# A change to a kernel

A Trainium2 kernel in Tile. Each change is traced through the code before it is run; then its result is given, and at the end why.

## The inputs

From the reference program:

~~~python
D_MODEL = 1024
BATCH = 1
SEQ = 512
DEPTH = 1
ROPE_THETA = 10000.0
NORM_EPS = 1e-6
GN_EPS = 1e-5
RET_HEADS = 4
RET_DK = 64
RET_DV = 128
RET_CHUNK = 128
NSA_HEADS = 8
NSA_KV_HEADS = 2
NSA_DK = 64
NSA_GROUP = NSA_HEADS // NSA_KV_HEADS
CMP_BLOCK = 32
CMP_STRIDE = 16
CMP_HID = 256
SLC_BLOCK = 64
SLC_TOPK = 16
SLC_LOCAL = 2
WINDOW = 512
NSA_QBLOCK = 128
SEL_BIG = 1e9
NEG = -1e30
D_RET = RET_HEADS * RET_DV
D_NSA = NSA_HEADS * NSA_DK
D_MIX = D_RET + D_NSA
RET_QK = RET_HEADS * RET_DK
NSA_KV = NSA_KV_HEADS * NSA_DK
NSA_GATES = 3 * NSA_HEADS
SPLITS = [RET_QK, RET_QK, D_RET, D_RET, D_NSA] + [NSA_KV] * 6 + [NSA_GATES]
IN_COLS = sum(SPLITS)
D_FF = 2816
CONV_WIDTH = 3
kernel_name = 'hybrid_retention_nsa_convffn_sandwich'
_drawn_inputs = setup_inputs
def setup_inputs(seed: int = 0) -> dict:
    key = jax.random.key(seed)
    ks = jax.random.split(key, 20)
    L = DEPTH
    def nrm(k, shape, scale):
        return jax.random.normal(k, shape, jnp.float32) * scale
    def gain(k, shape):
        return 1.0 + 0.02 * jax.random.normal(k, shape, jnp.float32)
    return {
        'x': nrm(ks[0], (BATCH, SEQ, D_MODEL), 1.0),
        'norm_mix_pre': gain(ks[1], (L, D_MODEL)),
        'w_in': nrm(ks[2], (L, D_MODEL, IN_COLS), D_MODEL ** -0.5),
        'ret_gn_w': gain(ks[3], (L, D_RET)),
        'cmp_k_pos': nrm(ks[4], (L, CMP_BLOCK, NSA_DK), 0.02),
        'cmp_k_w1': nrm(ks[5], (L, CMP_BLOCK * NSA_DK, CMP_HID), (CMP_BLOCK * NSA_DK) ** -0.5),
        'cmp_k_w2': nrm(ks[6], (L, CMP_HID, NSA_DK), CMP_HID ** -0.5),
        'cmp_v_pos': nrm(ks[7], (L, CMP_BLOCK, NSA_DK), 0.02),
        'cmp_v_w1': nrm(ks[8], (L, CMP_BLOCK * NSA_DK, CMP_HID), (CMP_BLOCK * NSA_DK) ** -0.5),
        'cmp_v_w2': nrm(ks[9], (L, CMP_HID, NSA_DK), CMP_HID ** -0.5),
        'w_out': nrm(ks[10], (L, D_MIX, D_MODEL), D_MIX ** -0.5),
        'norm_mix_post': gain(ks[11], (L, D_MODEL)),
        'norm_ffn_pre': gain(ks[12], (L, D_MODEL)),
        'ffn_w_up': nrm(ks[13], (L, D_MODEL, 2 * D_FF), D_MODEL ** -0.5),
        'ffn_conv': nrm(ks[14], (L, CONV_WIDTH, 2 * D_FF), CONV_WIDTH ** -0.5),
        'ffn_w_down': nrm(ks[15], (L, D_FF, D_MODEL), D_FF ** -0.5),
        'norm_ffn_post': gain(ks[16], (L, D_MODEL)),
    }
def setup_inputs(seed=0):
    import zlib
    import numpy as np
    out = dict(_drawn_inputs(seed))
    spreads = {}
    factors = {'ret_gn_w': 3.929,
     'cmp_k_pos': 64.0,
     'cmp_v_pos': 6.579,
     'norm_mix_post': 3.439,
     'norm_ffn_pre': 3.483,
     'norm_ffn_post': 17.482}
    for name, (base, spread) in spreads.items():
        noise = np.random.default_rng([zlib.crc32(name.encode()), seed]).standard_normal(out[name].shape)
        drawn = base * np.exp(spread * noise) if base else spread * noise
        out[name] = __import__('jax').numpy.asarray(drawn.astype(out[name].dtype))
    for name, factor in factors.items():
        out[name] = (out[name] * factor).astype(out[name].dtype)
    return out
~~~

## The kernel

This version passes the check below. Parts that the changes do not touch are left out, as marked.

~~~python
from contextlib import ExitStack
import numpy as np
import concourse.bacc as bacc
import concourse.bass as bass
import concourse.tile as tile
from concourse import mybir
F32 = mybir.dt.float32
F32R = mybir.dt.float32r
AF = mybir.ActivationFunctionType
ALU = mybir.AluOpType
AX = mybir.AxisListType
P = 128
NC = 32
D = 1024
S = 512
NT = 4
KT = 8
NF = 2816 // P
NEG = -1e30
RH = 4
GELU_C = 0.7978845608028654
ORDER = (1, 2, 3, 0)
FILL = (17.3, 16.1, 17.8, 15.1, 5)
SCALE = "ADP"
EAGER = 200.0
ENGS = (0, 1, 1, 0)
SLACK = 20.0
SLOPE = 0
def _rope_tables(pos, dim):
    inv = 1.0 / (10000.0 ** (np.arange(0, dim, 2, dtype=np.float32) / np.float32(dim)))
    ang = pos.astype(np.float32)[:, None] * inv.astype(np.float32)[None, :]
    c, s = np.cos(ang).astype(np.float32), np.sin(ang).astype(np.float32)
    return np.concatenate([c, c], 1), np.concatenate([-s, s], 1)
class _Pack:
    def __init__(self):
        self.parts, self.off, self.n = [], {}, 0
    def add(self, name, a):
        a = np.ascontiguousarray(a, dtype=np.float32).reshape(P, -1)
        self.off[name] = (self.n, a.shape[1])
        self.parts.append(a)
        self.n += a.shape[1]
    def array(self):
        return np.ascontiguousarray(np.concatenate(self.parts, 1))
def _constants():
# ... lines 45 to 53 left out
    pk.add("rmask", np.where(i[:, None] <= i[None, :], 1.0, 0.0))
    end = np.arange(32) * 16 + 31
    tok = np.arange(S).reshape(NT, P).T
    ok = end[None, None, :] <= tok[:, :, None]
    pk.add("cadd", np.where(ok, 0.0, NEG))
    pk.add("cmul", np.where(ok, 1.0, 0.0))
# ... lines 60 to 65 left out
    cc, cs = _rope_tables(np.tile(end, 4), 64)
    pk.add("hsel", np.equal(i[:, None] // 32, np.arange(4)[None, :]))
    pk.add("Cc", cc)
    pk.add("Sc", cs)
    return pk
def _layout(inp):
    f = lambda n: np.asarray(inp[n])
    x = f("x")[0]
    d = {"x": np.ascontiguousarray(x)}
    d["xT"] = np.ascontiguousarray(x.T.reshape(4, 2, P, S).transpose(0, 2, 1, 3))
    w = f("w_in")[0]
    o = np.cumsum([0, 256, 256, 512, 512, 512, 128, 128, 128, 128, 128, 128, 24])
    rq, rk, rv, rg, nq, kcm, vcm, ksl, vsl, kwn, vwn, ng = [w[:, o[i]:o[i + 1]] for i in range(12)]
    def kpack(m, n):
        k, c = m.shape
        return np.ascontiguousarray(m.reshape(k // (P * n), n, P, c).transpose(0, 2, 1, 3))
    for name, cols in (("w_rg", [rg]), ("w_k", [ksl, kwn, kcm, vcm]), ("w_v", [vsl, vwn, ng]),
                       ("w_nq", [nq]), ("w_rqk", [rq, rk]), ("w_rv", [rv])):
        d[name] = kpack(np.concatenate(cols, 1), 2)
    for kv in "kv":
        m = f(f"cmp_{kv}_w1")[0].reshape(2, 16, 64, 256).transpose(0, 2, 1, 3).reshape(P, 16, 256)
        d[f"w1{kv}"] = np.ascontiguousarray(m.reshape(P, 4, 4, 256).transpose(1, 0, 2, 3))
    wo = f("w_out")[0]
    ret = wo[:512]
    nsa = wo[512:].reshape(2, 2, 2, 64, D).transpose(0, 2, 1, 3, 4).reshape(512, D)
    wo = np.concatenate([nsa, ret], 0)
    d["wo0"] = kpack(wo[:, :512], 2)
    d["wo1"] = kpack(wo[:, 512:], 2)
    up = f("ffn_w_up")[0].reshape(KT, P, 2, NF, P)
    d["wup"] = np.ascontiguousarray(up.transpose(3, 2, 1, 0, 4))
    d["wdn"] = np.ascontiguousarray(f("ffn_w_down")[0].reshape(NF, P, 1, D))
    d["bcast"] = np.stack([f("norm_mix_post")[0], f("norm_ffn_pre")[0], f("norm_ffn_post")[0]], 0)
    d["gnw"] = np.ascontiguousarray(f("ret_gn_w"))
    d["nw"] = np.ascontiguousarray(f("norm_mix_pre")[0].reshape(KT, P).T)
    sm = _Pack()
    pos = np.stack([np.tile(f(f"cmp_{kv}_pos")[0].reshape(2, 16, 64).transpose(2, 0, 1), (2, 1, 1)) for kv in "kv"], 2)
    sm.add("pos", pos)
    sm.add("cw", f("ffn_conv")[0].reshape(3, 2 * NF, P).transpose(2, 1, 0))
    for kv in "kv":
        sm.add(f"w2{kv}", f(f"cmp_{kv}_w2")[0].reshape(2, P, 64).transpose(1, 0, 2))
    d["small"] = sm.array()
    cn = _constants()
    d["consts"] = cn.array()
    return d, sm.off, cn.off
PE, ACT, DVE, POOL, SP = "tensor", "scalar", "vector", "gpsimd", "sync"
WAIT = {PE: (0, 197, 197, 197, 100), ACT: (275, 34, 142, 195, 100), DVE: (210, 150, 127, 160, 100),
        POOL: (205, 61, 60, 95, 100), SP: (160, 160, 160, 160, 0)}
WAIT = {a: dict(zip((PE, ACT, DVE, POOL, SP), w)) for a, w in WAIT.items()}
HAM = 3413.0
OUTS = ("out", "accum_out", "ap")
def size(ap):
    return int(np.prod([n for _, n in ap.ap[1:]]))
class _Op:
    __slots__ = ("idx", "alts", "rank", "deps", "nwait", "users", "news", "tiles", "start", "end", "eng", "ready", "gelu", "floor", "load", "port", "late")
class _Plan:
    def __init__(self, nc):
        self.nc, self.ops, self.slots, self.hist, self.order_of = nc, [], {}, {}, {}
        self.rank, self.floor, self.late = 0, None, 0
    def engine(self, *names):
        plan = self
        class proxy:
            def __getattr__(self, method):
                return lambda *a, **k: plan.record(names, method, a, k)
        return proxy()
    def tile(self, pool, shape, dt, name, tag, bufs):
        t = pool.tile(shape, dt, name=name, tag=tag, bufs=bufs)
        self.slots[t.tensor.name] = (tag, bufs)
        return t
    @staticmethod
    def region(ap):
# ... lines 136 to 141 left out
        for st, n in ap.ap[1:]:
            if st:
                offs = (offs[:, None] + st * np.arange(n)[None, :]).reshape(-1)
        bits = np.zeros(int(offs.max()) + 1, np.uint8)
        bits[offs] = 1
        return parts, int.from_bytes(np.packbits(bits, bitorder="little").tobytes(), "little")
    def record(self, names, method, a, k):
        return self.add({n: (method, a, k) for n in names})
    def add(self, alts):
        op = _Op()
        method, a, k = next(iter(alts.values()))
        op.idx, op.rank = len(self.ops), (self.rank, len(self.ops))
        op.alts = {n: (*x, self.cost(n, *x)) for n, x in alts.items()}
        op.load, op.late = 0.0, self.late
        op.port = {n: self.shared(n, *x) for n, x in alts.items()}
        if PE in alts:
            op.load = size(a[1]) / (2.4 if method == "transpose" else 1.2)
        op.gelu = next((x for x in list(a) + list(k.values()) if x in (AF.Gelu_apprx_tanh, AF.Exp, AF.Tanh)), None)
        op.deps, op.users, op.news, op.tiles = {}, [], [], set()
        acc = [(x, i == 0 or n in OUTS) for i, (n, x) in enumerate([(str(i), x) for i, x in enumerate(a)] + list(k.items()))
               if isinstance(x, bass.AP)]
        for ap, w in acc:
            name = ap.tensor.name
            if name not in self.slots:
                continue
            op.tiles.add(name)
            if name not in self.hist:
                self.hist[name] = []
                op.news.append(name)
                self.order_of[name] = len(self.order_of)
            pm, fm = self.region(ap)
            psum = bass.MemoryType.PSUM in str(ap.space)
            keep = []
            for e in self.hist[name]:
                j, w2, pm2, fm2 = e
                hit = pm & pm2 and fm & fm2
                if hit and j != op.idx and (w or w2 or psum and self.ops[j].alts.keys() != alts.keys()):
                    op.deps[j] = op.deps.get(j, False) or (w2 and not w)
                if not (w and hit and not (pm2 & ~pm) and not (fm2 & ~fm)):
                    keep.append(e)
            keep.append((op.idx, w, pm, fm))
            self.hist[name] = keep
        op.floor = self.floor if any(x[0] == "dma_start" for x in alts.values()) else None
        self.ops.append(op)
        return op
    @staticmethod
    def shared(eng, method, a, k):
        if eng not in (DVE, POOL) or method in ("dma_start", "memset"):
            return False
        aps = [x for i, x in enumerate(a) if i] + [x for n, x in k.items() if n not in OUTS]
        n = sum(isinstance(x, bass.AP) and size(x) > 1 and bass.MemoryType.PSUM not in str(x.space) for x in aps)
        return n > (method not in ("tensor_copy", "tensor_scalar")) if eng == DVE else n > 0
    @staticmethod
    def cost(eng, method, a, k):
        aps = [x for x in list(a) + list(k.values()) if isinstance(x, bass.AP)]
        n = max(size(x) for x in aps[:2]) if len(aps) > 1 else size(aps[0])
        psum = any(bass.MemoryType.PSUM in str(x.space) for x in aps)
        ptr = [x for x in aps[1:] if size(x) == 1]
        if method == "dma_start":
            return 475.0 if eng == SP else 1000.0
        if method == "memset":
            return 60 + n / 2.0
        if eng == PE:
            if method == "transpose":
                return 2 * size(a[2]) / 2.4 + 3
            m, n = size(a[1]), size(a[2])
            if a[1].dtype == F32:
                return max(4 * n / 2.4, 2 * m / 1.2) + 4
            return n / 2.4 + 13.4
        if eng == ACT:
            return (52 if psum else 93) + 0.834 * n + 93 * len(ptr)
        if eng == DVE:
            if method == "reciprocal":
                return 60 + 8.4 * n
            if method in ("tensor_scalar", "tensor_copy") and not psum:
                return 62 + n / 1.92 + 65 * len(ptr)
            return 69 + n / 0.96 + (60 * len(ptr) if method == "scalar_tensor_tensor" else 0)
# ... lines 219 to 221 left out
    def schedule(self):
# ... lines 223 to 228 left out
        for op in ops:
            if op.floor is not None and op.floor.idx not in op.deps:
                op.deps[op.floor.idx] = False
            op.nwait = len(op.deps)
            op.ready = 560.0
            for j in op.deps:
                ops[j].users.append(op)
            for t in op.news:
                tag, bufs = self.slots[t]
                queue.setdefault(tag, []).append(t)
                free.setdefault(tag, [(0.0, SP)] * bufs)
        live = set()
        head = {tag: 0 for tag in queue}
        tend = {}
        clock = {PE: 0.0, ACT: 0.0, DVE: 0.0, POOL: 0.0, SP: 0.0}
        avail = {e: [] for e in clock}
        table, dma, begun = None, 0.0, 0.0
        port = {DVE: 0.0, POOL: 0.0}
        cold, window, busy = True, 0, 0.0
        order = []
        def release(op):
            for e in op.alts:
                avail[e].append(op)
# ... lines 252 to 254 left out
        def beside(op, e):
            return port[POOL if e == DVE else DVE] if op.port[e] else 0.0
# ... lines 257 to 269 left out
        while len(order) < len(ops):
            best = None
            for e, now in clock.items():
                pick, first = [], None
                for op in avail[e]:
# ... lines 275 to 281 left out
                    at = max(at, beside(op, e))
                    if len(op.alts) > 1 and any(
                            max(clock[x], op.ready, beside(op, x)) + op.alts[x][3] + EAGER < max(now, op.ready, beside(op, e)) + op.alts[e][3]
                            for x in op.alts if x != e):
                        continue
                    pick.append((at, op))
                    if first is None or at < first:
                        first = at
                if pick:
                    at, op = min((x for x in pick if x[0] <= first + SLACK), key=lambda x: x[1].rank)
                    if best is None or at < best[2]:
                        best = (e, op, at)
# ... lines 294 to 296 left out
            method, a, k, cost = op.alts[e]
            if e == ACT and op.gelu is not None:
                kind = op.gelu == AF.Gelu_apprx_tanh
                if table is not None and table != kind:
                    cost += 1283
                table = kind
            if e == PE:
                begun = at
                w = int(at / HAM)
                if w > window:
                    share = busy / HAM if w == window + 1 else 0.0
                    cold = share < 0.4 or (cold and share < 0.7)
                    window, busy = w, 0.0
                if cold:
                    cost = 2 * cost
                busy += min(cost, (w + 1) * HAM - at)
                if at + cost > (w + 1) * HAM:
                    share = busy / HAM
                    cold = share < 0.4 or (cold and share < 0.7)
                    window, busy = w + 1, at + cost - (w + 1) * HAM
            op.eng, op.start, op.end = e, at, at + cost
            if op.port[e]:
                port[e] = op.end
            clock[e] = op.end
            if method == "dma_start":
                nbytes = a[0].size() * 4 if callable(a[0].size) else a[0].size * 4
                dma = max(dma, op.end) + nbytes / (175.0 if "accum_op" in k else 350.0)
                op.end = dma + (2000 if e == SP else 4000) + op.late
            for x in op.alts:
                avail[x].remove(op)
            for t in op.tiles - live:
                tag = self.slots[t][0]
                free[tag].pop(0)
                head[tag] += 1
            live |= op.tiles
            for t in op.tiles:
                users[t] -= 1
                tend[t] = max(tend.get(t, (0.0, SP)), (op.end, e))
                if not users[t]:
                    tag = self.slots[t][0]
                    free[tag].append(tend[t])
                    free[tag].sort()
            for u in op.users:
                for x in u.alts:
                    u.ready = max(u.ready, clock[e] if u.floor is op else op.end + WAIT[e][x])
                u.nwait -= 1
                if not u.nwait:
# ... lines 344 to 347 left out
    def emit(self, tc):
        with tc.manual_schedule():
            for op in self.schedule():
                method, a, k, _ = op.alts[op.eng]
                i = getattr(getattr(self.nc, op.eng), method)(*a, **k)
                op.ready = i.ins.name
def _body(ctx, tc, io, out, soff, coff):
    nc = tc.nc
    cp = ctx.enter_context(tc.tile_pool(name="cp", bufs=1))
    st = ctx.enter_context(tc.tile_pool(name="st", bufs=4))
    gp = ctx.enter_context(tc.tile_pool(name="gp", bufs=1))
    pp = ctx.enter_context(tc.tile_pool(name="pp", bufs=1, space=bass.MemoryType.PSUM))
    plan = _Plan(nc)
    pe, act, dve, pool, sync = (plan.engine(e) for e in (PE, ACT, DVE, POOL, SP))
    dve_pool = plan.engine(DVE, POOL)
    engs = (dve, dve_pool, pool)
    W1E, ROPEK, ROPEQ, TCE = (engs[i] for i in ENGS)
    cnt = [0]
    def nm(s):
        cnt[0] += 1
        return f"{s}_{cnt[0]}"
    def s4(shape, dt=F32, n="s"):
        return plan.tile(gp, shape, dt, nm(n), "s4", 12)
    def av(shape, dt=F32, n="a"):
        return plan.tile(gp, shape, dt, nm(n), "av", 4)
    def vv(shape, dt=F32, n="v"):
        return plan.tile(gp, shape, dt, nm(n), "vv", 2)
    def k8(shape, dt=F32, n="k"):
        return plan.tile(gp, shape, dt, nm(n), "k8", 5)
    def s2(shape, dt=F32, n="t"):
        return plan.tile(gp, shape, dt, nm(n), "s2", 6)
    def f2(shape, dt=F32, n="t"):
        return plan.tile(gp, shape, dt, nm(n), "f2", 6)
    def pt(shape, dt=F32, n="P"):
        return plan.tile(gp, shape, dt, nm(n), "P", 8)
    def small(shape, dt=F32, n="ce"):
        return plan.tile(gp, shape, dt, nm(n), "ce", 4)
    def tiny(shape, n="y"):
        return plan.tile(gp, shape, F32, nm(n), "tiny", 16)
    def keep(shape, dt=F32, n="c"):
        n = nm(n)
        return plan.tile(cp, shape, dt, n, n, 1)
    def acc(n="acc"):
        return plan.tile(pp, [P, 512], F32, nm(n), "acc", 4)
    def mps(n="m"):
        return plan.tile(pp, [P, 512], F32, nm(n), "m", 3)
    def pvps(n="pv"):
        return plan.tile(pp, [P, 512], F32, nm(n), "pv", 1)
    def copy(o, i, scale=None, engs="A"):
        k = {} if scale is None else {"scale": scale}
        alts = {}
        if "A" in engs:
            alts[ACT] = ("activation", (o, i, AF.Copy), k)
        for c, e in (("D", DVE), ("P", POOL)):
            if c in engs and scale is None:
                alts[e] = ("tensor_copy", (o, i), {})
            elif c in engs and e == POOL:
                alts[e] = ("tensor_tensor", (o, i, scale.to_broadcast(list(o.shape))), {"op": ALU.mult})
            elif c in engs:
                alts[e] = ("tensor_scalar", (o, i, scale, None), {"op0": ALU.mult})
        plan.add(alts)
    def f(ap):
        return ap.bitcast(F32)
    loaded = [None]
    def loadw(src, a, b, wide=False, raw=None, queues=(sync, sync), pieces=1):
        raw = raw or plan.tile(st, [P, a, b], F32, nm("raw"), "raw", 2)
        n = a // pieces
        for q in range(pieces):
            loaded[0] = queues[q].dma_start(raw[:, q * n:q * n + n], src[:, q * n:q * n + n])
        if wide:
            both = k8([P, 2, a, b], F32R, "wb")
            return raw, both[:, 0], both[:, 1]
        return raw, plan.tile(st, [P, a, b], F32R, nm("wh"), "wh", 4), plan.tile(st, [P, a, b], F32R, nm("wl"), "wl", 4)
    def castw(src, a, b, wide=False, spare=False):
        if wide:
            both = k8([P, 2, a, b], F32R, "wb")
            wh, wl = both[:, 0], both[:, 1]
        elif spare:
            wh, wl = (plan.tile(st, [P, a, b], F32R, nm(n), "raw", 2) for n in ("wh", "wl"))
        else:
            wh, wl = (plan.tile(st, [P, a, b], F32R, nm(n), n, 4) for n in ("wh", "wl"))
        loaded[0] = pool.dma_start(wh, src)
        copy(wl, f(wh), scale=-1.0)
        pool.dma_start(wl, src, accum_op=ALU.add)
        return wh, wl
    def splitw(w, q=slice(None), eng=dve, hi="A"):
        raw, wh, wl = w
        copy(wh[:, q], raw[:, q], engs=hi)
        eng.tensor_tensor(wl[:, q], raw[:, q], f(wh[:, q]), op=ALU.subtract)
        return wh, wl
    def nextw(src, a, b, eng=dve_pool, **k):
        return splitw(loadw(src, a, b, **k), eng=eng)
    sm = keep([P, io["small"].shape[1]], F32, "sm")
    xh, xl = [], []
    nw = keep([P, KT], F32, "nw")
    mhalf = keep([P, 8], F32, "mhalf")
    pool.memset(mhalf, -0.5)
    act.activation(tiny([P, 8], "warm"), mhalf, AF.Exp)
    junk = keep([P, 512], mybir.dt.bfloat16, "junk")
    dve.memset(junk, 0.0)
    wps = pvps("warm")
    for _ in range(14):
        pe.matmul(wps, junk[:, 0:P], junk, start=True, stop=True)
    cn = keep([P, io["consts"].shape[1]], F32, "cn")
    xraw, xnat = [], []
    def load_x(j):
        xraw.append(s4([P, 2, S], n="xraw"))
        for a in range(2):
            sync.dma_start(xraw[j][:, a, :], io["xT"][j, :, a, :])
            if j == 0 and a == 0:
                sync.dma_start(nw, io["nw"])
    def split_x(j, parts=(0, 1)):
        raw = xraw[j]
        if 0 in parts:
            xh.append(s4([P, 2, S], F32R, "xh"))
            xl.append(s4([P, 2, S], F32R, "xl"))
        h, l = xh[j], xl[j]
        for a in parts:
            sc = nw[:, 2 * j + a:2 * j + a + 1]
            copy(h[:, a, :], raw[:, a, :], scale=sc)
            dve.scalar_tensor_tensor(l[:, a, :], raw[:, a, :], sc, f(h[:, a, :]), op0=ALU.mult, op1=ALU.subtract)
    def C(name):
        o, n = coff[name]
        return cn[:, o:o + n]
    def M(name):
        o, n = soff[name]
        return sm[:, o:o + n]
    ident = C("ident")
    ropeC = C("C").rearrange("p (t d) -> p t d", t=NT)
    ropeS = C("S").rearrange("p (t d) -> p t d", t=NT)
    gnw = keep([P, 512], F32, "gnw")
    def rsqrt(o, var, n):
        pool.tensor_tensor(o, var, mhalf[:, :n], op=ALU.pow)
    ss = keep([P, 4], F32, "ss")
    rstd = keep([P, 4], F32, "rstd")
    nrstd = keep([P, 4], F32, "nrstd")
    hrstd = keep([P, 4], F32, "hrstd")
    ksr = keep([P, 4, RH], F32, "ksr")
    def input_squares():
        for t in range(NT):
            raw = xnat[t]
            act.activation(raw, raw, AF.Square, accum_out=ss[:, t:t + 1])
    def input_norm():
        dve.tensor_scalar(ss, ss, 1.0 / D, 1e-6, op0=ALU.mult, op1=ALU.add)
        rsqrt(rstd, ss, 4)
        dve.tensor_scalar(nrstd, rstd, -1.0, None, op0=ALU.mult)
        dve.tensor_scalar(hrstd, rstd, 0.5, None, op0=ALU.mult)
        dve.tensor_tensor(ksr, rstd.unsqueeze(2).to_broadcast([P, 4, RH]),
                          C("ks").unsqueeze(1).to_broadcast([P, 4, RH]), op=ALU.mult)
    def mm3(o, ah, al, bh, bl, start, stop, **k):
        pe.matmul(o, ah, bh, start=start, stop=False, **k)
        pe.matmul(o, ah, bl, start=False, stop=False, **k)
        pe.matmul(o, al, bh, start=False, stop=stop, **k)
    class Chunk:
        def __init__(self, src, lh, ll, ncols, evac, first=0):
            self.first = first
            self.src, self.lh, self.ll, self.n, self.evac = src, lh, ll, ncols, evac
            self.acc = [acc() for _ in range(NT)]
        def part(self, js, pre=None):
            if 0 < plan.rank <= 20 and js[0] >= self.first:
                W = {j: castw(self.src[j], 2, self.n, spare=j == 0) for j in js}
            else:
                W = {j: pre or nextw(self.src[j], 2, self.n, eng=dve if plan.rank else dve_pool) for j in js}
# ... lines 511 to 521 left out
        def run(self):
            for j in range(4):
                self.part([j])
    def rope(o, xr, nh, t, outdup=False, split=None, eng=dve):
        temp = f2
        ct = ropeC[:, t, :].unsqueeze(1)
# ... lines 528 to 530 left out
        eng.tensor_tensor(a, xr, ct.to_broadcast([P, nh, 64]), op=ALU.mult)
# ... lines 532 to 542 left out
    def transpose(o, i):
        n = i.shape[0]
        pe.transpose(o, i, ident[:n, :n])
    def transpose4(bank, src):
        m = bank("tp").rearrange("p (a b) -> p a b", a=4)
        for q in range(4):
            transpose(m[:, q, :], src(q))
        return m
    G = []
    def ev_rg(t, a):
        g = G[0][:, t, :]
        th = f2([P, 512], n="th")
        act.activation(th, a, AF.Tanh, scale=hrstd[:, t:t + 1])
        copy(g, a, scale=hrstd[:, t:t + 1])
        dve.scalar_tensor_tensor(g, th, 1.0, g, op0=ALU.add, op1=ALU.mult)
        dve_pool.tensor_tensor(g, g, gnw, op=ALU.mult)
    KH, KL = k8([P, 2, 2, NC + S], F32R, "KH"), k8([P, 2, 2, NC + S], F32R, "KL")
    TC = [k8([P, 16, 2, 2, 32], F32R, "Tc") for _ in range(2)]
# ... lines 561 to 564 left out
    def ev_k(t, a):
        xr = pt([P, 4, 64], n="xr")
        copy(xr, a[:, 0:256].rearrange("p (h d) -> p h d", h=4), scale=rstd[:, t:t + 1])
        kc = pt([P, 256], n="kc")
        copy(kc, a[:, 256:512], scale=rstd[:, t:t + 1])
        kbuf[t] = xr, kc
    def post_k(t):
        ts = slice(t * P, (t + 1) * P)
# ... lines 573 to 580 left out
        U = f2([P, 2, 2, 16, 8], n="U")
# ... lines 582 to 598 left out
    VV = [vv([P, 2, 4, 2, 64], F32R, "VV") for _ in range(2)]
    igates = keep([P, NT, 3, 8], F32, "igates")
    def ev_v(t, a):
        av = a[:, 0:256].rearrange("p (h d) -> p h d", h=4)
        v = VV[t // 2][:, t % 2]
        copy(v[:, :, 0, :], av, scale=rstd[:, t:t + 1])
        dve.scalar_tensor_tensor(v[:, :, 1, :], av, rstd[:, t:t + 1], f(v[:, :, 0, :]), op0=ALU.mult, op1=ALU.subtract)
        g = igates[:, t].rearrange("p a b -> p (a b)")
        act.activation(g, a[:, 256:280], AF.Exp, scale=nrstd[:, t:t + 1])
        dve.tensor_scalar(g, g, 1.0, None, op0=ALU.add)
    TQ = [av([P, 4, 2, P], F32R, "TQ") for _ in range(NT)]
    def ev_nq(t, a):
        xr = pt([P, 8, 64], n="xr")
        copy(xr, a.rearrange("p (h d) -> p h d", h=8), scale=rstd[:, t:t + 1])
        qbuf[t] = xr
    def post_nq(t):
        qn = f2([P, 8, 64], n="qn")
        rope(qn, qbuf[t], 8, t, eng=ROPEQ)
        m = transpose4(mps, lambda q: qn[:, 2 * q:2 * q + 2, :].rearrange("p a d -> p (a d)"))
        for e in range(2):
            r = slice(64 * e, 64 * e + 64)
            z = slice(64 - 64 * e, 128 - 64 * e)
            copy(TQ[t][r, :, e, :], m[r])
            dve.tensor_tensor(TQ[t][z, :, e, :], m[r], f(TQ[t][r, :, e, :]), op=ALU.subtract)
    KC = keep([P, 2, 2, NC], F32R, "KC")
    VC = keep([P, 2, 2, 64], F32R, "VC")
    cbank = []
    def compress_mm(kv, j4):
        if len(cbank) <= kv:
            cbank.append((mps if kv else pvps)("cacc"))
        a = cbank[kv][:, 0:256]
        wh, wl = nextw(io["w1v" if kv else "w1k"][j4], 4, 256, eng=W1E, raw=s4([P, 4, 256], n="raw"))
        for jj in range(4):
            j = 4 * j4 + jj
            lhs = TC[kv][:, j].rearrange("p a g n -> p (a g n)")
            pe.matmul(a, lhs, wh[:, jj, :], start=j == 0, stop=False)
            pe.matmul(a, lhs, wl[:, jj, :], start=False, stop=j == 15)
# ... lines 636 to 646 left out
        act.activation(u, u, AF.Tanh, scale=GELU_C)
# ... lines 648 to 670 left out
        cc, cs = C("Cc"), C("Sc")
# ... lines 672 to 692 left out
        def __init__(self, g, qb):
            self.g, self.qb, self.N = g, qb, P * (qb + 1)
            self.qts = [TQ[qb][:, 2 * g + h // 2, h % 2, :] for h in range(4)]
            self.sums, self.rr, self.nmx = tiny([P, 12], "sums"), tiny([P, 12], "rr"), tiny([P, 8], "nmx")
            self.gt = igates[:, qb, :, 4 * g:4 * g + 4]
            self.Ps, self.pv, self.e = [None, None], None, None
        def gate(self, b):
            s = slice(4 * b, 4 * b + 4)
            r = self.rr[:, s]
            dve.scalar_tensor_tensor(r, self.sums[:, s], 1e-30, self.gt[:, b, :], op0=ALU.max, op1=ALU.mult)
            dve.reciprocal(r, r)
        def scores(self, m, h, bs, k0):
            for k, (start, stop) in ((KH, (True, False)), (KL, (False, True))):
                pe.matmul(m, self.qts[h], k[:, bs, self.g, k0:NC + self.N], start=start, stop=stop)
        def weights(self, b, h, m, p):
            c = 4 * b + h
            dve.tensor_tensor_reduce(p, m, mask[:, S - self.N:], scale=-0.125, scalar=3e38,
                                     op0=ALU.add, op1=ALU.min, accum_out=self.nmx[:, c:c + 1])
            act.activation(p, p, AF.Exp, bias=self.nmx[:, c:c + 1], scale=-1.0, accum_out=self.sums[:, 4 + c:5 + c])
            self.Ps[b].append(p)
        def weigh(self, b):
            self.gate(b + 1)
            for i, p in enumerate(self.Ps[b]):
                sc = self.rr[:, 4 * (b + 1) + i:4 * (b + 1) + i + 1]
                copy(p, p, scale=sc, engs=SCALE)
# ... lines 718 to 749 left out
            def trans(kb):
                m = transpose4(mps, lambda h: Ps[h][:, kb * P:(kb + 1) * P])
                ph, pl = s2([P, 4, P], F32R, "ph"), s2([P, 4, P], F32R, "pl")
                copy(ph, m)
                dve.tensor_tensor(pl, m, f(ph), op=ALU.subtract)
                parts[kb] = ph, pl
            def pvmm(kb):
                ph, pl = parts[kb]
                v = VV[kb // 2][:, kb % 2, 2 * b + self.g].rearrange("p a d -> p (a d)")
                last = b == 1 and kb == self.qb
                pe.matmul(self.pv, v, ph.rearrange("p a b -> p (a b)"), start=b == 0 and kb == 0, stop=False)
                pe.matmul(self.pv, v, pl.rearrange("p a b -> p (a b)"), start=False, stop=last)
# ... lines 762 to 766 left out
        def cmask(self, m, h):
            if self.e is None:
                self.e = small([P, 4, NC])
            dve.tensor_tensor(self.e[:, h, :], m, cadd[:, self.qb, :], op=ALU.add)
# ... lines 771 to 773 left out
                m = mps("cs")[:, 0:8 * NC].rearrange("p (h a n) -> p h a n", h=4, a=2)
# ... lines 775 to 788 left out
        def cout(self):
            m = mps("ct")
            transpose(m[:, 0:P], self.e.rearrange("p h n -> p (h n)"))
            ch, cl = small([P, P], n="ch"), small([P, P], n="cl")
            copy(ch.bitcast(F32R), m[:, 0:P])
            dve.tensor_tensor(cl, m[:, 0:P], ch, op=ALU.subtract)
            vc = VC[:, self.g].rearrange("p a d -> p (a d)")
            for c in (ch, cl):
                cb = s2([P, 4, P], F32R, "cb")
                pool.tensor_tensor(cb, c.unsqueeze(1).to_broadcast([P, 4, P]),
                                   C("hsel").unsqueeze(2).to_broadcast([P, 4, P]), op=ALU.mult)
                pe.matmul(self.pv, vc, cb.rearrange("p h t -> p (h t)"), start=False, stop=False)
        def finish(self):
            g, ts = self.g, slice(self.qb * P, self.qb * P + P)
            lo = s2([64, 512], n="pvl")
            copy(lo, self.pv[64:128, :])
            for q in range(2):
                dve.tensor_tensor(y32[g][64 * q:64 * q + 64, :, ts],
                                  self.pv[0:64, 256 * q:256 * q + 256].rearrange("p (a b) -> p a b", a=2),
                                  lo[:, 256 * q:256 * q + 256].rearrange("p (a b) -> p a b", a=2), op=ALU.add)
    RN, RQ, RK, RV, rdefer = [], [], [], [], []
    def ret_alloc():
        RQ.append(s4([P, NT, 2, P], n="RQ"))
        RK.append(k8([P, NT, 2, 2, P], n="RK"))
        pool.memset(RK[0][0:64, :, :, 1, :], 0.0)
        pool.memset(RK[0][64:128, :, :, 0, :], 0.0)
        RV.append(k8([P, NT, 512], n="RV"))
        RN.append(s4([P, NT, 256], n="RN"))
        G.append(k8([P, NT, 512], n="G"))
# ... lines 818 to 824 left out
        def later():
            m = transpose4(acc, lambda q: (qn, kn)[q // 2][:, (q % 2) * P:(q % 2 + 1) * P])
            copy(RQ[0][:, t], m[:, 0:2, :])
            for q in range(2):
                r = slice(64 * q, 64 * q + 64)
                copy(RK[0][r, t, :, q, :], m[r, 2:4, :])
        rdefer.append(later)
    def ev_rv(t, a):
        copy(RV[0][:, t, :], a, scale=rstd[:, t:t + 1])
    yh, yl = [], []
    def y_alloc():
        for _ in range(4):
            yh.append(s4([P, 2, S], F32R, "yh"))
            yl.append(s4([P, 2, S], F32R, "yl"))
    RB = mps
    ST = keep([P, 2, 2, P], F32, "ST")
# ... lines 841 to 881 left out
    def ret_b(t):
        ts = slice(t * P, (t + 1) * P)
        g = G[0][:, t, :]
        dve_pool.tensor_tensor(g, g, RV[0][:, t, :], op=ALU.mult)
        m = transpose4(mps, lambda q: g[:, q * P:(q + 1) * P])
        for p in range(2):
            hi, lo = yh[2 + p][:, :, ts], yl[2 + p][:, :, ts]
            copy(hi, m[:, 2 * p:2 * p + 2, :])
            dve.tensor_tensor(lo, m[:, 2 * p:2 * p + 2, :], f(hi), op=ALU.subtract)
    def y_nsa(g, qb):
        ts = slice(qb * P, qb * P + P)
        copy(yh[g][:, :, ts], y32[g][:, :, ts])
        dve_pool.tensor_tensor(yl[g][:, :, ts], y32[g][:, :, ts], f(yh[g][:, :, ts]), op=ALU.subtract)
    mix = []
    sm2 = keep([P, NT, 2], F32, "sm2")
    def ev_wo0(t, a):
        mix.append(av([P, D], n="mix"))
        dve.tensor_tensor(mix[t][:, 0:512], a, wpost[:, 0:512], op=ALU.mult)
        act.activation(junk, a, AF.Square, accum_out=sm2[:, t, 0:1])
# ... lines 901 to 919 left out
        xnat.append(av([P, D], n="xnat"))
# ... lines 921 to 934 left out
    def compress_step(t):
        plan.floor = wfloor
        compress_mm(0, t)
        compress_mm(1, t)
        plan.floor = None
# ... lines 940 to 986 left out
    def rawtile(shape=(P, 2, 512)):
        return plan.tile(st, list(shape), F32, nm("raw"), "raw", 2)
    def rows(src, a, b):
        return [[x[:, k, :] for k in range(a)] for x in nextw(src, a, b, eng=dve)]
    def rows2(src, a, b, alloc):
        raw, n = rawtile((P, a, b)), a // 2
        sync.dma_start(raw, src)
        parts = [], []
        for q in range(2):
            hi, lo = (alloc([P, n, b], F32R, "w") for _ in range(2))
            copy(hi, raw[:, q * n:q * n + n])
            dve.tensor_tensor(lo, raw[:, q * n:q * n + n], f(hi), op=ALU.subtract)
            for k in range(n):
                parts[0].append(hi[:, k, :])
                parts[1].append(lo[:, k, :])
        return parts
    w1p = [rows(io["wo1"][j], 2, 512) for j in range(3)] + [rows2(io["wo1"][3], 2, 512, f2)]
    HT = S // 2
# ... lines 1005 to 1009 left out
        ts = slice(t * P, (t + 1) * P)
# ... lines 1011 to 1015 left out
        act.activation(junk, a, AF.Square, accum_out=sm2[:, t, 1:2])
# ... lines 1017 to 1038 left out
        ts = slice(t * P, (t + 1) * P)
# ... lines 1040 to 1058 left out
    def up(a, w, c0, c1):
        wh, wl = w
        for k in range(KT):
            bh, bl = h2h[k // 4][:, k % 4, c0:c1], h2l[k // 4][:, k % 4, c0:c1]
            pe.matmul(a[:, c0:c1], wh[k], bh, start=k == 0, stop=False)
            pe.matmul(a[:, c0:c1], wh[k], bl, start=False, stop=False)
            pe.matmul(a[:, c0:c1], wl[k], bh, start=False, stop=k == KT - 1)
    def conv(a, i):
        v = pt([P, S], n="v")
        copy(v, a, scale=cw[:, i, 2:3])
        dve.scalar_tensor_tensor(v[:, 1:], a[:, :S - 1], cw[:, i, 1:2], v[:, 1:], op0=ALU.mult, op1=ALU.add)
        dve.scalar_tensor_tensor(v[:, 2:], a[:, :S - 2], cw[:, i, 0:1], v[:, 2:], op0=ALU.mult, op1=ALU.add)
        return v
    def glu(i, ag, av):
        g = conv(ag, i)
        act.activation(g, g, AF.Gelu_apprx_tanh)
        v = conv(av, NF + i)
        (dve_pool if i >= PL else dve).tensor_tensor(acts[i // 2][:, i % 2, :], g, v, op=ALU.mult)
        if i % 2:
            act_sums(i // 2)
    NP = NF // 2
    PL = 2
    sm_s = []
    def act_sums(j):
        sm_s.append((f2 if j < 6 else s2)([P, 2, HT], n="S"))
        a, o = acts[j], sm_s[j]
        e = dve_pool
        e.tensor_tensor(o[:, 0], a[:, 0, HT:], a[:, 1, HT:], op=ALU.add)
        e.tensor_tensor(o[:, 1], o[:, 0], a[:, 0, 0:HT], op=ALU.subtract)
        e.tensor_tensor(a[:, 0, HT:], a[:, 0, 0:HT], a[:, 0, HT:], op=ALU.subtract)
    def part(b, src):
        copy(b[:, 1], src)
        dve.tensor_tensor(b[:, 0], src, f(b[:, 1]), op=ALU.subtract)
    def blk(pool, tag, bufs, dt=F32R):
        return plan.tile(pool, [P, 2, 4, P], dt, nm("b"), tag, bufs)
# ... lines 1094 to 1102 left out
        copy(s3, a11, scale=-1.0)
# ... lines 1104 to 1108 left out
    def prep(a11, a12, s1, s3, w):
        s24 = blk(st, "wl", 4, F32)
        b2, b4 = s24[:, 0], s24[:, 1]
        dve.tensor_tensor(b2, s1, a11, op=ALU.subtract)
        for n, src, tag in (("1", a11, "wh"), ("2", a12, "wh"), ("6", b2, "wh"), ("5", s1, "wh"), ("7", s3, "wl"), ("3", b4, "wl")):
            if n == "6":
                dve.tensor_tensor(b4, a12, b2, op=ALU.subtract)
            w[n] = blk(st, tag, 4)
            part(w[n], src)
        return w
    def strassen(i, w):
        G, X = acc("G"), mps("X")
        u, p5 = pt([P, 2, HT], n="u"), pt([P, HT], n="p5")
        def prod(n):
            o = {"2": G[:, 0:HT], "5": G[:, HT:], "3": G[:, HT:]}.get(n, X[:, 0:HT])
            bh, bl = MV[n]
            for k in range(4):
                wl, wh = (w[n][:, p, k, :] for p in range(2))
                pe.matmul(o, wh, bh[:, k], start=k == 0 and n in "125", stop=False, skip_group_check=True)
                pe.matmul(o, wh, bl[:, k], start=False, stop=False, skip_group_check=True)
                pe.matmul(o, wl, bh[:, k], start=False, stop=k == 3, skip_group_check=True)
# ... lines 1130 to 1151 left out
    MV = {n: (h2h[q][:, :, c:c + HT], h2l[q][:, :, c:c + HT]) for n, q, c in (("1", 0, 0), ("2", 1, 0), ("3", 1, HT))}
# ... lines 1153 to 1174 left out
    def split(src, hi, lo):
        copy(hi, src)
        dve.tensor_tensor(lo, src, f(hi), op=ALU.subtract)
    def part2(alloc, shape, n):
        return alloc(shape, F32R, n + "h"), alloc(shape, F32R, n + "l")
    def u_parts(j):
        u = part2(pt, [P, 2, HT], "a")
        split(acts[j][:, 0].rearrange("p (a b) -> p a b", a=2), *u)
        return u
    def v_parts(j):
        v = part2(pt, [P, 2, HT], "a")
        split(sm_s[j], *v)
        return v
    LATE = 800
    plan.late = LATE
    nxt = loads(PL)
    plan.late = 0
# ... lines 1192 to 1202 left out
    TAIL = 3
    FIN = 1
    PLAIN = 1
    t2s = {}
    room = {}
    def t_home(j):
        o = (j - 2) % 3
        room[j] = (av([P, 2, 512], n="T2"), 0) if j < 2 else (room[j - 1][0] if o else k8([P, 4, 512], n="T2"), o)
    def t3_load(j):
        t, o = room[j]
        t3 = t[:, o + 1]
        sync.dma_start(t3, wrow(j, 0)[:, 1])
        copy(t3, t3, scale=-1.0)
        pool.dma_start(t3, wrow(j, 1)[:, 1], accum_op=ALU.add)
    def wtile(n):
        return tuple(plan.tile(st, [P, 2, 512], F32R, nm(m), m, 4) for m in ("wh", "wl"))
    def product(o, a, b, tt, start, stop, **k):
        (ah, al), (bh, bl) = a, b
        ts = slice(tt * P, tt * P + P)
        mm3(o, ah[:, ts], al[:, ts], bh, bl, start, stop, **k)
    def wrow(j, odd):
        return io["wdn"][2 * j + odd].rearrange("p a (b c) -> p (a b) c", b=2)
    def t_sums(j):
        we = rawtile()
        plan.floor = sync.dma_start(we, wrow(j, 0))
        if PLAIN <= j + 1 < NP:
            t3_load(j + 1)
        plan.floor = None
        t, o = room[j]
        t2, t3 = t[:, o], t[:, o + 1]
        if j < PLAIN:
            wo = rawtile()
            sync.dma_start(wo[:, 1], wrow(j, 1)[:, 1])
            dve.tensor_tensor(t3, wo[:, 1], we[:, 1], op=ALU.subtract)
        dve.tensor_tensor(we[:, 1], we[:, 1], we[:, 0], op=ALU.subtract)
        dve.tensor_tensor(t2, t3, we[:, 0], op=ALU.add)
        t2s[j] = t2
# ... lines 1240 to 1242 left out
        return x, y
    for j in range(NP):
        t_home(j)
    DA = {n: [t("d") for t in ts] for n, ts in (("1", (acc, acc)), ("5", (acc, acc)), ("6", (mps, mps)), ("7", (mps, pvps)))}
    for j in range(NP):
        x, y = t_sums(j)
        u = uv[0] if j == 0 else u_parts(j)
        v = uv[1] if j == 0 else v_parts(j)
        jobs = {"1": (u, 0, x, 0), "5": (v, 0, x, 1), "6": (v, 1, y, 0), "7": (u, 1, y, 1)}
        for n in "1567" if j < NP - 1 else "1675":
            l, li, r, ri = jobs[n]
            for tt in range(2):
                product(DA[n][tt], [q[:, li] for q in l], [q[:, ri] for q in r], tt, j == 0, j == NP - 1)
    base = {}
    for tt in range(2):
        b = k8([P, 4, 512], n="base")
        x1, u3, u4, c22 = (b[:, q] for q in range(4))
        copy(x1, DA["1"][tt])
        dve.tensor_tensor(u4, DA["6"][tt], x1, op=ALU.add)
        dve.tensor_tensor(u3, DA["7"][tt], u4, op=ALU.add)
        dve.tensor_tensor(c22, DA["5"][tt], u3, op=ALU.add)
        dve.tensor_tensor(DA["5"][tt], DA["5"][tt], u4, op=ALU.add)
        base[tt], base[2 + tt] = (DA["1"][tt], DA["5"][tt]), (u3, c22)
    E = {"4": [mps("d") for _ in range(2)], "2": DA["1"], "3": DA["5"]}
    def norm(t, parts, o=None):
        o = o or base[t]
        ts = slice(t * P, (t + 1) * P)
        s = tiny([P, 4], "fs")
        for c, e in enumerate(parts):
            b = base[t][c]
            if e is not None:
                dve.tensor_tensor(b, e, b, op=ALU.add)
            act.activation(junk, b, AF.Square, scale=D ** -0.5, accum_out=s[:, c:c + 1])
        dve.scalar_tensor_tensor(s[:, 2:3], s[:, 0:1], 1e-6, s[:, 1:2], op0=ALU.add, op1=ALU.add)
        rsqrt(s[:, 3:4], s[:, 2:3], 1)
        plan.rank = 22
        for c in range(2):
            dve.tensor_tensor(o[c], base[t][c], wfin[:, c * 512:c * 512 + 512], op=ALU.mult)
        plan.rank = 21
        for c in range(2):
            cs = slice(c * 512, c * 512 + 512)
            dve.scalar_tensor_tensor(o[c], o[c], s[:, 3:4], x2[t][:, cs], op0=ALU.mult, op1=ALU.add)
            sync.dma_start(out[ts, cs], o[c])
        plan.rank = 20
    def t_last(j):
        copy(t2s[j], t2s[j], scale=-1.0)
        return pool.dma_start(t2s[j], wrow(j, 1)[:, 0], accum_op=ALU.add)
    lasts = [t_last(j) for j in range(2)]
    for j in range(NP):
        if j + 2 < NP:
            lasts.append(t_last(j + 2))
        t = plan.tile(st, [P, 2, 512], F32R, nm("t"), ("wh", "wl")[j % 2], 4)
        split(t2s[j], t[:, 0], t[:, 1])
        a22 = pt([P, 2, HT], F32R, "a")
        split(acts[j][:, 1, HT:], a22[:, 0], a22[:, 1])
        for tt in range(2):
            product(E["4"][tt], (a22[:, 0], a22[:, 1]), (t[:, 0], t[:, 1]), tt, j == 0, j == NP - 1)
    ends = []
    x2 = [None] * NT
    wfin = s4([P, D], n="wfin")
    def last_loads():
        sync.dma_start(wfin, io["bcast"][2:3, :].to_broadcast([P, D]))
        for t in (2, 3, 0, 1):
            x2[t] = (vv, av, s4, s4)[t]([P, D], n="x2")
            sync.dma_start(x2[t], io["x2"][t * P:(t + 1) * P, :]).deps[spills[t].idx] = False
    pair = k8([P, 2, 2, 512], n="late")
    outs = k8([P, 2, 2, 512], n="o")
    late = [pair[:, 0], pair[:, 1], s4([P, 2, 512], n="late")]
    for j in range(NP):
        wo = rawtile() if j < NP - TAIL else late[j - NP + TAIL]
        load = sync.dma_start(wo, wrow(j, 1))
        if j == FIN:
            plan.floor = load
            last_loads()
            plan.floor = None
        dve.tensor_tensor(sm_s[j][:, 1], acts[j][:, 1, 0:HT], sm_s[j][:, 1], op=ALU.subtract)
        z = wtile("z") if j < NP - TAIL else part2(s4, [P, 2, 512], "z")
        split(wo, *z)
        a12, a4 = pt([P, 2, HT], F32R, "a"), pt([P, 2, HT], F32R, "a")
        split(acts[j][:, 1, 0:HT], a12[:, 0], a12[:, 1])
        split(sm_s[j][:, 1], a4[:, 0], a4[:, 1])
        jobs = {n: ((a[:, 0], a[:, 1]), [q[:, i] for q in z]) for n, a, i in (("2", a12, 0), ("3", a4, 1))}
        ends.append(jobs)
        if j < NP - TAIL:
            for n in "23":
                for tt in range(2):
                    product(E[n][tt], *jobs[n], tt, False, False, skip_group_check=True)
        if j == FIN:
            for tt in range(2):
                norm(2 + tt, (E["4"][tt], None))
    def end(n, tt):
        for j in range(NP - TAIL, NP):
            product(E[n][tt], *ends[j][n], tt, False, j == NP - 1, skip_group_check=True)
    for tt in range(2):
        end("2", tt)
        end("3", tt)
        norm(tt, (None, None), [outs[:, tt, c] for c in range(2)])
    plan.emit(tc)
def kernel(**inputs):
    from concourse.bass_utils import run_bass_kernel_spmd
    arrays, soff, coff = _layout(inputs)
    nc = bacc.Bacc("TRN2", target_bir_lowering=False, num_devices=1, dynamic_dma_scratch_size=8192)
    io = {k: nc.dram_tensor(k, v.shape, F32, kind="ExternalInput").ap() for k, v in arrays.items()}
    io["x2"] = nc.dram_tensor("x2_dram", (S, D), F32, kind="Internal").ap()
    out = nc.dram_tensor("out_0_dram", (S, D), F32, kind="ExternalOutput").ap()
    with tile.TileContext(nc) as tc, ExitStack() as ctx:
        _body(ctx, tc, io, out, soff, coff)
    r = run_bass_kernel_spmd(nc, [arrays], core_ids=[0])
    return r.results[0]["out_0_dram"].reshape(1, S, D)
~~~

## The check

Each version is built for the chip and then run in the instruction-level simulator with its race detector on. The run must end, and the outputs must be finite and agree with the reference within bounds. A version can fail by a data race, a semaphore race, a deadlock, NaN or inf, wrong values, a read of memory that it has not written, or a refusal by the build. The simulator fills memory that was never written with NaN and refuses most reads of bytes that still belong to an earlier tile. Tile gives a tile its slot at its first write; tiles of one tag take their slots in the order in which the code first writes them, while other ready work may be reordered; a deadlock over slots is found when the kernel is built.

## Change 1, to the kernel above

~~~diff
--- before.py
+++ after.py
@@ -96,7 +96,7 @@
     d["wdn"] = np.ascontiguousarray(f("ffn_w_down")[0].reshape(NF, P, 1, D))
     d["bcast"] = np.stack([f("norm_mix_post")[0], f("norm_ffn_pre")[0], f("norm_ffn_post")[0]], 0)
     d["gnw"] = np.ascontiguousarray(f("ret_gn_w"))
-    d["nw"] = np.ascontiguousarray(f("norm_mix_pre")[0].reshape(KT, P).T)
+    d["x0"] = np.concatenate([d["xT"][0, :, 0, :], f("norm_mix_pre")[0].reshape(KT, P).T], 1)
     sm = _Pack()
     pos = np.stack([np.tile(f(f"cmp_{kv}_pos")[0].reshape(2, 16, 64).transpose(2, 0, 1), (2, 1, 1)) for kv in "kv"], 2)
     sm.add("pos", pos)
@@ -198,7 +198,7 @@
         psum = any(bass.MemoryType.PSUM in str(x.space) for x in aps)
         ptr = [x for x in aps[1:] if size(x) == 1]
         if method == "dma_start":
-            return 475.0 if eng == SP else 1000.0
+            return 1000.0 if eng == POOL else 475.0
         if method == "memset":
             return 60 + n / 2.0
         if eng == PE:
@@ -321,7 +321,7 @@
             if method == "dma_start":
                 nbytes = a[0].size() * 4 if callable(a[0].size) else a[0].size * 4
                 dma = max(dma, op.end) + nbytes / (175.0 if "accum_op" in k else 350.0)
-                op.end = dma + (2000 if e == SP else 4000) + op.late
+                op.end = dma + (4000 if e == POOL else 2000) + op.late
             for x in op.alts:
                 avail[x].remove(op)
             for t in op.tiles - live:
@@ -439,23 +439,28 @@
         return splitw(loadw(src, a, b, **k), eng=eng)
     sm = keep([P, io["small"].shape[1]], F32, "sm")
     xh, xl = [], []
-    nw = keep([P, KT], F32, "nw")
+    first = k8([P, 2 * S + KT], n="xraw")
+    nw = first[:, S:S + KT]
     mhalf = keep([P, 8], F32, "mhalf")
     pool.memset(mhalf, -0.5)
     act.activation(tiny([P, 8], "warm"), mhalf, AF.Exp)
     junk = keep([P, 512], mybir.dt.bfloat16, "junk")
     dve.memset(junk, 0.0)
     wps = pvps("warm")
-    for _ in range(14):
+    for _ in range(11):
         pe.matmul(wps, junk[:, 0:P], junk, start=True, stop=True)
     cn = keep([P, io["consts"].shape[1]], F32, "cn")
     xraw, xnat = [], []
     def load_x(j):
-        xraw.append(s4([P, 2, S], n="xraw"))
+        if j == 0:
+            xraw.append([first[:, 0:S], first[:, S + KT:]])
+            sync.dma_start(first[:, 0:S + KT], io["x0"])
+            sync.dma_start(xraw[0][1], io["xT"][0, :, 1, :])
+            return
+        raw = s4([P, 2, S], n="xraw")
+        xraw.append([raw[:, a, :] for a in range(2)])
         for a in range(2):
-            sync.dma_start(xraw[j][:, a, :], io["xT"][j, :, a, :])
-            if j == 0 and a == 0:
-                sync.dma_start(nw, io["nw"])
+            sync.dma_start(xraw[j][a], io["xT"][j, :, a, :])
     def split_x(j, parts=(0, 1)):
         raw = xraw[j]
         if 0 in parts:
@@ -464,8 +469,8 @@
         h, l = xh[j], xl[j]
         for a in parts:
             sc = nw[:, 2 * j + a:2 * j + a + 1]
-            copy(h[:, a, :], raw[:, a, :], scale=sc)
-            dve.scalar_tensor_tensor(l[:, a, :], raw[:, a, :], sc, f(h[:, a, :]), op0=ALU.mult, op1=ALU.subtract)
+            copy(h[:, a, :], raw[a], scale=sc)
+            dve.scalar_tensor_tensor(l[:, a, :], raw[a], sc, f(h[:, a, :]), op0=ALU.mult, op1=ALU.subtract)
     def C(name):
         o, n = coff[name]
         return cn[:, o:o + n]
@@ -1264,6 +1269,22 @@
         dve.tensor_tensor(DA["5"][tt], DA["5"][tt], u4, op=ALU.add)
         base[tt], base[2 + tt] = (DA["1"][tt], DA["5"][tt]), (u3, c22)
     E = {"4": [mps("d") for _ in range(2)], "2": DA["1"], "3": DA["5"]}
+    def last_norm(t, o):
+        ts = slice(t * P, (t + 1) * P)
+        s = tiny([P, 6], "fs")
+        cols = ((0, 0, 512), (1, 0, 256), (1, 256, 512))
+        for i, (c, a, b) in enumerate(cols):
+            end("23"[c], t, slice(a, b))
+            act.activation(junk[:, a:b], base[t][c][:, a:b], AF.Square, scale=D ** -0.5, accum_out=s[:, i:i + 1])
+            dve.tensor_tensor(o[c][:, a:b], base[t][c][:, a:b], wfin[:, c * 512 + a:c * 512 + b], op=ALU.mult)
+            if i:
+                dve.scalar_tensor_tensor(s[:, 2 + i:3 + i], s[:, 2 + i if i > 1 else 0:3 + i if i > 1 else 1],
+                                         1e-6 if i == 1 else 0.0, s[:, i:i + 1], op0=ALU.add, op1=ALU.add)
+        rsqrt(s[:, 5:6], s[:, 4:5], 1)
+        for i, (c, a, b) in enumerate(cols):
+            cs = slice(c * 512 + a, c * 512 + b)
+            dve.scalar_tensor_tensor(o[c][:, a:b], o[c][:, a:b], s[:, 5:6], x2[t][:, cs], op0=ALU.mult, op1=ALU.add)
+            (sync, act, sync)[i].dma_start(out[ts, cs], o[c][:, a:b])
     def norm(t, parts, o=None):
         o = o or base[t]
         ts = slice(t * P, (t + 1) * P)
@@ -1330,13 +1351,18 @@
         if j == FIN:
             for tt in range(2):
                 norm(2 + tt, (E["4"][tt], None))
-    def end(n, tt):
+    def end(n, tt, cs=slice(0, 512)):
         for j in range(NP - TAIL, NP):
-            product(E[n][tt], *ends[j][n], tt, False, j == NP - 1, skip_group_check=True)
+            a, b = ends[j][n]
+            product(E[n][tt][:, cs], a, [x[:, cs] for x in b], tt, False, j == NP - 1, skip_group_check=True)
     for tt in range(2):
-        end("2", tt)
-        end("3", tt)
-        norm(tt, (None, None), [outs[:, tt, c] for c in range(2)])
+        o = [outs[:, tt, c] for c in range(2)]
+        if tt:
+            last_norm(tt, o)
+        else:
+            end("2", tt)
+            end("3", tt)
+            norm(tt, (None, None), o)
     plan.emit(tc)
 def kernel(**inputs):
     from concourse.bass_utils import run_bass_kernel_spmd
~~~

### Trace

1. The diff, hunk by hunk.
 - `_layout`: input `nw` [128, 8] is dropped; `x0` [128, 520] is added.
 - `cost` and `schedule`: the DMA model is 1000/4000 for `POOL` and 475/2000 for every other engine.
 - Prologue: `nw` leaves pool `cp` and becomes `first[:, S:S + KT]`, with `first` of tag `k8` (5 slots). Warm-up matmuls go from 14 to 11. `xraw[0]` leaves tag `s4`.
 - `split_x`: `raw[:, a, :]` becomes `raw[a]`.
 - New `last_norm`: a `tiny` tile `s` of 6 columns, `base[1]` (PSUM banks `DA["1"][1]` and `DA["5"][1]`), `junk`, `outs`, and one DMA on `act`.
 - `end` gets a column slice; the last loop calls `last_norm` for `tt = 1`.

2. Contents of `x0`. `xT` has shape (4, 128, 2, 512), so `d["xT"][0, :, 0, :]` is [128, 512]. The gains `reshape(KT, P).T` are [128, 8], and the concatenation is [128, 520]. The destination `first[:, 0:S + KT]` is 512 + 8 = 520 wide. `first[:, S + KT:]` runs from 520 to 1032, which is 512 wide, and receives `io["xT"][0, :, 1, :]`. For j = 3, a = 1, `nw[:, 7:8]` is column 519 of `first`, written by the first DMA. Every byte read in `split_x` has a writer under the new name. `io["nw"]` has no remaining printed user.

3. Does `first` starve tag `k8`? Its slot needs 1032 × 4 = 4128 bytes; `KH` alone needs 2·2·544·4 = 8704, so the slot size does not grow. It takes one of five slots when `load_x(0)` writes it. Its last printed readers are the `split_x` calls, which need only loaded x, gains and `s4` slots. The `s4` demand there is 3 raw + 4 `xh` + 4 `xl` = 11 of 12, one fewer than before. None of those operations waits on a later `k8` tile, so the slot is returned. The lines that call `load_x` and `split_x` are left out, so their exact place cannot be shown; the printed dependences form no cycle.

4. The `s4` and warm-up changes. `raw = s4([P, 2, S])` with `[raw[:, a, :] for a in range(2)]` gives [128, 512] views, the same shapes that `split_x` consumed. `copy(h[:, a, :], raw[a], scale=sc)` is still an ACT activation with a [128, 1] scale, and the DVE operation has equal widths. The 11 warm matmuls write a `pv` bank that nobody reads for values. The cost model affects order only.

5. `end` with a slice. For `tt = 0` the default `slice(0, 512)` reproduces the former widths. For `tt = 1`, `end("2", 1, 0:512)`, then `end("3", 1, 0:256)` and `end("3", 1, 256:512)`. Each runs j = 8, 9, 10 (`NP` = 11, `TAIL` = 3), with `stop` at j = 10 and `start` False throughout. The earlier matmuls set the written bits over all 512 columns of `DA["5"][1]`, and the DVE write of `u4` into it does not change those bits. Each half therefore accumulates its own columns once for each j. The left operand `ah[:, ts]` with `ts` = 128:256 fits HT = 256.

6. Can PE write columns 256:512 of `DA["5"][1]` while ACT or DVE reads 0:256 of the same bank? The Trainium skill's PSUM page makes a simultaneous access by two engines to one bank and quadrant a collision, even at disjoint columns. The `region` body is partly left out, so the plan's own edge cannot be shown. The instructions are nevertheless emitted through Tile's tracker, which serializes same-bank accesses of two engines within one tensor. Those waits point to earlier instructions in the emitted order, so they add no cycle.

7. The output DMAs. `cols` are (0, 0, 512), (1, 0, 256), (1, 256, 512), giving `out` columns 0:512, 512:768, 768:1024: disjoint and complete. The middle one is issued from `act`; the skill's DMA page lists ACT as a hardware-descriptor issuer, so a plain store there is legal. `o[c][:, a:b]` is written by DVE before each store and the tracker carries that dependence. `wfin` slices are 0:512, 512:768 and 768:1024, matching.

8. The sums in `s = tiny([P, 6], "fs")`, by hand. The activations write columns 0, 1 and 2 through `accum_out=s[:, i:i + 1]`.
 - i = 0: `if i:` is false, so there is no combining operation.
 - i = 1: output `s[:, 3:4]`. The slice `2 + i if i > 1 else 0:3 + i if i > 1 else 1` parses as lower bound `(2 + i) if i > 1 else 0` and upper bound `(3 + i) if i > 1 else 1`, hence 0:1. So column 3 = (s0 + 1e-6) + s1.
 - i = 2: output `s[:, 4:5]`. The same slice gives lower bound 4 and upper bound 5. So column 4 = (column 4 + 0.0) + s2.

9. Who writes column 4 before that read? The writers of `s` up to that point are columns 0, 1, 2 (ACT) and 3 (DVE at i = 1). The only writer of column 4 is the same i = 2 instruction, whose `in0` is column 4. No memset of `s` exists. Column 3, holding s0 + s1 + 1e-6, is read by nothing afterwards: `rsqrt(s[:, 5:6], s[:, 4:5], 1)` reads only column 4. The read is of bytes that this tile never wrote, on every schedule.

10. What do those bytes hold? Tag `tiny` has 16 slots, and many earlier tiles went through them: `sums` and `rr` with 12 columns, `nmx` with 8, and other `fs` tiles with 4. A slot once used by `sums`, `rr` or `nmx` had its column 4 written by the earlier tile; the simulator refuses such a read. If the slot's bytes were never written, they are the NaN fill. Both are an uninitialised read, met at this DVE instruction before `rsqrt` and the final stores.

11. Does anything at build time come first? The operand shapes are all [128, 1] on this DVE instruction, its output may equal its input, and `pow` on `pool` is used as in `norm`. Widths elsewhere match per steps 2 to 7. No deadlock follows from step 3. The plan records a dependence only on earlier accesses, so the missing writer raises nothing in the printed `add`.

12. Weighing. Moving x and the gains into `first`, the bank sharing in step 6 and the DMA on `act` all close on the printed lines or the tracker. The certain fault is the i = 2 combine, reading `s[:, 4:5]` where no write of that tile has gone before. The expected failure is a read of memory unwritten by its tile, in the last normalization for rows 128:256.

Verdict before the run: it reads memory that it has not written, or goes out of bounds (chance of passing: 3 in 100).

### Result

The version read memory that it had not written, or went out of bounds.

~~~text
RuntimeError: Attempt to read data for sbuf tensor fs_1249_1315 (id: 1013) accessed memory that's potentially conflicting with
  - rr_205_271 (line 131, 
~~~

## Trying a fix

Step 9 found it: the combine at i = 2 reads column 4 of `s` before any write. The message names `s` as fs_1249_1315, conflicting with rr_205_271, a 12-column `tiny` tile as in step 10; the rest is cut. The operand must be column 3, the sum made at i = 1.

~~~diff
--- before.py
+++ after.py
@@ -1279,5 +1279,5 @@
             dve.tensor_tensor(o[c][:, a:b], base[t][c][:, a:b], wfin[:, c * 512 + a:c * 512 + b], op=ALU.mult)
             if i:
-                dve.scalar_tensor_tensor(s[:, 2 + i:3 + i], s[:, 2 + i if i > 1 else 0:3 + i if i > 1 else 1],
+                dve.scalar_tensor_tensor(s[:, 2 + i:3 + i], s[:, 3 * i - 3:3 * i - 2],
                                          1e-6 if i == 1 else 0.0, s[:, i:i + 1], op0=ALU.add, op1=ALU.add)
         rsqrt(s[:, 5:6], s[:, 4:5], 1)
~~~

The slice is 0:1 at i = 1 and 3:4 at i = 2, so column 4 becomes s0 + 1e-6 + s1 + s2 and every operand has a writer. No tile, size or instruction is added; the new edge from column 3 to column 4 runs forward. What remains is a second fault in what follows the stopped read: `rsqrt`, the scaled adds and the three stores, one of them on `act`. Their widths and columns agree, so a pass is likely. Chance of passing: 93 in 100.

The patched version passed the check.

The run confirms the repair: the check that had stopped at this read now completes with values within bounds; the patched version was not run on a chip. The patch cures the fault, since the epsilon and all three partial sums reach `rsqrt`. It adds only the order that the sum needs and gives up no part of the change. Adding s2 in place into column 3, and reading that column in `rsqrt`, would also serve. No run tested another hunk alone.

## Why change 1 failed

The deciding rule is in the stated check: most reads of bytes that still belong to an earlier tile are refused, and this DVE read is one of them. A tile that takes a used `tiny` slot inherits no values, so each column that is read needs an earlier writer in its own tile.

Before the change, `norm` handled these rows. It summed two columns in one instruction, `s[:, 0:1]` and `s[:, 1:2]`, both filled by `accum_out`, so no partial sum had to be carried.

A chip would be harmed (not run): `rsqrt` would take stale bytes plus s2, losing s0, s1 and the epsilon, so rows 128:256 would be scaled wrongly.

The trace in hindsight. The real cause was reached. Steps 8 and 9 decided it, by working both bounds of the slice for i = 1 and i = 2 and listing the writers of `s`; both hold.

Step 10 left two cases open, an earlier tile's bytes or the NaN fill; the result settles it as an `rr` tile's bytes. The failing version was built and ran as far as this read, which settles step 3's slot question for the build. Step 3 rested partly on left-out callers, and step 6 on the tracker with `region` partly left out. The patched version passed with the race detector on, so the bank sharing of step 6 raised nothing in the simulator. Step 4 is wrong that the cost model affects order only: `schedule` also compares costs to choose the engine of an operation with several entries in `op.alts`, and `emit` issues it on `op.eng`. That error does not touch the cause, since the combine is a `dve` operation with one entry.

To carry over. For every element read from a scratch tile, name an earlier write to it in that same tile. Where a slice bound depends on a loop index or a condition, evaluate both bounds for every trip first.
